# A change to a kernel

A Trainium2 kernel in Tile for eight cores. Each change is traced through the code before it is run; then its result is given, and at the end why.

## The inputs

From the reference program:

~~~python
D_MODEL = 1024
BATCH = 1
SEQ = 4096
DEPTH = 1
CHUNK = 64
EPS = 1e-6
DN_HEADS = 4
DN_HEAD_DIM = 128
DN_WIDTH = DN_HEADS * DN_HEAD_DIM
CONV_K = 4
SW_HEADS = 8
SW_KV_HEADS = 2
SW_GROUP = SW_HEADS // SW_KV_HEADS
SW_HEAD_DIM = 64
SW_WIDTH = SW_HEADS * SW_HEAD_DIM
SW_KV_WIDTH = SW_KV_HEADS * SW_HEAD_DIM
WINDOW = 128
WINDOW_CHUNKS = WINDOW // CHUNK
ROPE_THETA = 10000.0
D_MIX = DN_WIDTH + SW_WIDTH
IN_SPLITS = (DN_WIDTH, DN_WIDTH, DN_WIDTH, DN_WIDTH, DN_HEADS, DN_HEADS,
             SW_WIDTH, SW_KV_WIDTH, SW_KV_WIDTH, SW_WIDTH)
IN_COLS = int(sum(IN_SPLITS))
IN_OFFSETS = [int(o) for o in np.cumsum(IN_SPLITS)[:-1]]
kernel_name = "hybrid_gated_deltanet_swa_sink_sandwich"
_drawn_inputs = setup_float32
def setup_float32(seed: int = 0) -> dict:
    key = jax.random.key(0)
    ks = jax.random.split(key, 12)
    x = jax.random.normal(ks[0], (BATCH, SEQ, D_MODEL), jnp.float32)
    pre_norm_w = 1.0 + 0.05 * jax.random.normal(ks[1], (DEPTH, D_MODEL), jnp.float32)
    w_in = jax.random.normal(ks[2], (DEPTH, D_MODEL, IN_COLS), jnp.float32) * D_MODEL ** -0.5
    conv_w = jax.random.normal(ks[3], (DEPTH, CONV_K, 3 * DN_WIDTH), jnp.float32) * CONV_K ** -0.5
    a_init = jax.random.uniform(ks[4], (DEPTH, DN_HEADS), jnp.float32, 1.0, 16.0)
    dn_a_log = jnp.log(a_init)
    dt = jnp.exp(jax.random.uniform(ks[5], (DEPTH, DN_HEADS), jnp.float32,
                                    np.log(1e-3), np.log(1e-1)))
    dn_dt_bias = dt + jnp.log(-jnp.expm1(-dt))
    dn_out_norm_w = 1.0 + 0.05 * jax.random.normal(ks[6], (DEPTH, DN_HEAD_DIM), jnp.float32)
    sw_sinks = 0.5 * jax.random.normal(ks[7], (DEPTH, SW_HEADS), jnp.float32)
    w_out = jax.random.normal(ks[8], (DEPTH, D_MIX, D_MODEL), jnp.float32) * D_MIX ** -0.5
    post_norm_w = 1.0 + 0.05 * jax.random.normal(ks[9], (DEPTH, D_MODEL), jnp.float32)
    return {"x": x, "pre_norm_w": pre_norm_w, "w_in": w_in, "conv_w": conv_w,
            "dn_a_log": dn_a_log, "dn_dt_bias": dn_dt_bias, "dn_out_norm_w": dn_out_norm_w,
            "sw_sinks": sw_sinks, "w_out": w_out, "post_norm_w": post_norm_w}
def setup_float32(seed=0):
    import zlib
    import numpy as np
    out = dict(_drawn_inputs(seed))
    spreads = {}
    factors = {'sw_sinks': 64.0}
    for name, (base, spread) in spreads.items():
        noise = np.random.default_rng([zlib.crc32(name.encode()), seed]).standard_normal(out[name].shape)
        drawn = base * np.exp(spread * noise) if base else spread * noise
        out[name] = __import__('jax').numpy.asarray(drawn.astype(out[name].dtype))
    for name, factor in factors.items():
        out[name] = (out[name] * factor).astype(out[name].dtype)
    return out
def setup_inputs():
    return {k: jnp.asarray(v).astype(jnp.bfloat16) for k, v in setup_float32(0).items()}
~~~

## The kernel

This version passes the check below.

~~~python
from contextlib import ExitStack
import numpy as np
from concourse import bass, mybir
from concourse.replica_groups import get_cc_xor_peer_info
BF = mybir.dt.bfloat16
F32 = mybir.dt.float32
A = mybir.AluOpType
AF = mybir.ActivationFunctionType
AX = mybir.AxisListType
T = 256
NW = 2
HALO = 64
W0 = 3
D = 1024
NEG = -1.0e30
LEVELS = ((1, 2), (2, 8), (8, 32), (32, 128))
C_Q, C_K, C_V, C_ZA, C_BA, C_QB, C_KB, C_VB, C_ZB = 0, 512, 1024, 1536, 2048, 2056, 2568, 2696, 2824
ALL = [list(range(8))]
def input_shard_spec():
    return {}
def _const_f32():
    i = np.arange(128)
    tri = (i[:, None] <= i[None, :]).astype(np.float32)
    ones = np.ones((128, 128), np.float32)
    return np.concatenate([tri, ones], 1)
def _const_misc():
    i = np.arange(128)
    j, k = i[:, None], i[None, :]
    cols = [np.eye(128), np.where(j > k, NEG, 0.0)]
    for b, big in LEVELS:
        cols.append(((j // big == k // big) & (j // b < k // b)).astype(np.float32))
    rot = np.zeros((64, 64))
    for a in range(32):
        rot[a, a + 32] = -1.0
        rot[a + 32, a] = 1.0
    for g in range(2):
        dup = np.zeros((128, 128))
        dup[g * 64 + (i % 64), i] = 1.0
        r = np.zeros((128, 128))
        r[g * 64:(g + 1) * 64, :] = np.concatenate([rot.T, rot.T], 1)
        cols += [dup, r]
    rf = np.zeros((128, 128))
    rf[:64, :64] = rot.T
    rf[64:, 64:] = rot.T
    cols.append(rf)
    cols.append(np.ones((128, 128)))
    return np.concatenate(cols, 1).astype(np.float32)
def _const_trig():
    pos = np.arange(-HALO, 4096, dtype=np.float64)
    p = np.arange(128) % 32
    ang = (10000.0 ** (-p * 2.0 / 64.0))[:, None] * pos[None, :]
    return np.stack([np.cos(ang), np.sin(ang)], 1).astype(np.float32)
def kernel(tc, ins, outs):
    nc = tc.nc
    with ExitStack() as es:
        _body(tc, nc, es, ins, outs)
def _body(tc, nc, es, ins, outs):
    cst = es.enter_context(tc.sbuf_pool(name="cst", bufs=1))
    wk = es.enter_context(tc.sbuf_pool(name="wk", bufs=1))
    pools = {n: es.enter_context(tc.psum_pool(name="ps" + n, bufs=b)) for n, b in (("A", 3), ("B", 3), ("C", 2))}
    x, w_in = ins["x"], ins["w_in"]
    out = outs[0]
    ACT, DVE, POOL, SP = nc.scalar, nc.vector, nc.gpsimd, nc.sync
    clk = [0.0]
    class _Tensor:
        def _cost(self, o, rows):
            n = 1
            for d in o.shape[1:]:
                n *= d
            clk[0] += max(30.0, n * 0.52) * (4 if rows.dtype == F32 else 1)
        def matmul(self, out_, lhsT, rhs, **kw):
            self._cost(out_, lhsT)
            return nc.tensor.matmul(out_, lhsT=lhsT, rhs=rhs, **kw)
        def transpose(self, out_, in_, identity):
            self._cost(out_, in_)
            return nc.tensor.transpose(out_, in_, identity)
    PE = _Tensor()
    def ptile(shape, dt=F32, tag="A"):
        return pools[tag].tile(shape, dt, name="ps" + tag, tag="ps" + tag)
    def run(*gens):
        live = [[0.0, g_] for g_ in gens]
        for e_ in live:
            e_[0] = clk[0]
        while live:
            pick = next((e_ for e_ in live if e_[0] <= clk[0]), None)
            if pick is None:
                pick = min(live, key=lambda e_: e_[0])
                clk[0] = pick[0]
            try:
                lat = next(pick[1])
                pick[0] = clk[0] + lat
            except StopIteration:
                live.remove(pick)
    def seq(*gens):
        for g_ in gens:
            yield from g_
    flags = set()
    def wait_flag(f):
        while f not in flags:
            yield 300.0
    def set_flag(f):
        flags.add(f)
        yield 0.0
    pid = nc.partition_id()
    NC = T // 64
    groups = {"id": -1, "prev": [], "cur": [], "load": None}
    sets = {0: "natural_log_exp_and_others", 1: "silu_and_others"}
    def _after(late, early):
        tc.add_manual_dep(late.ins, early.ins.name, mybir.DependencyInfo(mybir.DependencyClass.NoSync, mybir.DependencyReason.DATA), reason="act table")
    def act(out_, in_, func, grp=0, **kw):
        G = groups
        if grp != G["id"]:
            G["id"] = grp
            G["prev"], G["cur"] = G["cur"], []
            G["load"] = ACT.preload_act_table_set(sets[grp % 2])
            for p_ in G["prev"]:
                _after(G["load"], p_)
        r_ = ACT.activation(out_, in_, func, **kw)
        _after(r_, G["load"])
        G["cur"].append(r_)
        return r_
    cur = {"g": 0}
    def lx(out_, in_, func, **kw):
        return act(out_, in_, func, grp=cur["g"], **kw)
    def load_x(w):
        t0 = w * 8 * T
        h = wk.tile([64, D], BF, name="xh", bufs=2)
        m = [wk.tile([128, D], BF, name="yo" if w else "xn", bufs=2) for _ in range(T // 128)]
        for t in range(T // 128):
            SP.dma_start(out=m[t][:], in_=x[0, bass.ds(pid * T + (t0 + t * 128), 128), :])
        if w == 0:
            SP.dma_start(out=h[:], in_=x[0, bass.ds((pid * T + (4096 - HALO)) % 4096, HALO), :])
        else:
            SP.dma_start(out=h[:], in_=x[0, bass.ds(pid * T + (t0 - HALO), HALO), :])
        return h, m
    xt = {0: load_x(0)}
    t_f = nc.inline_tensor(_const_f32(), name="c_f32")
    t_m = nc.inline_tensor(_const_misc(), name="c_misc")
    t_t = nc.inline_tensor(_const_trig(), name="c_trig")
    first = np.zeros((8, 128, 1), np.float32)
    first[1:] = 1.0
    t_h = nc.inline_tensor(first, name="c_first")
    fm = np.zeros((8, 1, 128), np.float32)
    fm[0, 0, :64] = NEG
    t_fm = nc.inline_tensor(fm, name="c_fm")
    W = cst.tile([128, 8, 3336], BF, name="W")
    wv = w_in[0].rearrange("(k p) c -> p k c", p=128)
    def load_w(c0, c1):
        SP.dma_start(out=W[:, :, c0:c1], in_=wv[:, :, c0:c1])
    load_w(C_K, C_K + 256)
    load_w(C_K + 256, C_V)
    cf = cst.tile([128, 256], F32, name="cf")
    SP.dma_start(out=cf[:], in_=t_f[:, :])
    tri, ones_f = cf[:, 0:128], cf[:, 128:256]
    nm = 12
    cm = cst.tile([128, nm, 128], BF, name="cm")
    POOL.dma_start(out=cm[:].rearrange("p a b -> p (a b)"), in_=t_m[:, :])
    ident, negm = cm[:, 0, :], cm[:, 1, :]
    lvm = [cm[:, 2 + i, :] for i in range(4)]
    dup = [(cm[:, 6 + 2 * g, :], cm[:, 7 + 2 * g, :]) for g in range(2)]
    rfull = cm[:, 10, :]
    ones_b = cm[:, 11, :]
    hm = cst.tile([64, 1], F32, name="hm")
    SP.dma_start(out=hm[:], in_=t_h[bass.ds(pid, 1), 0:64, :].rearrange("a p f -> p (a f)"))
    fmf = cst.tile([1, 128], F32, name="fmf")
    SP.dma_start(out=fmf[:], in_=t_fm[bass.ds(pid, 1), :, :].rearrange("a p f -> p (a f)"))
    fmb = cst.tile([1, 128], BF, name="fmb")
    DVE.tensor_copy(fmb[:], fmf[:])
    trig = []
    for w in range(NW):
        tb = wk.tile([128, 2, HALO + T], BF, name="trb", bufs=2)
        POOL.dma_start(out=tb[:], in_=t_t[:, :, bass.ds(pid * T + w * 8 * T, HALO + T)])
        trig.append(tb)
    vec = cst.tile([64, 128], BF, name="vec")
    DVE.memset(vec[:], 0)
    SP.dma_start(out=vec[0:8, :], in_=ins["pre_norm_w"][0, :].rearrange("(k p) -> k p", p=128))
    SP.dma_start(out=vec[8:56, :], in_=ins["conv_w"][0, :, :].rearrange("i (c p) -> (i c) p", p=128))
    SP.dma_start(out=vec[56:57, :], in_=ins["dn_out_norm_w"][:, :])
    pv = ptile([128, 64], BF)
    PE.transpose(pv[:], vec[:], ident[0:64, 0:64])
    vecT = cst.tile([128, 64], F32, name="vecT")
    DVE.tensor_copy(vecT[:], pv[:])
    wpre, cw, wn = vecT[:, 0:8], vecT[:, 8:56], vecT[:, 56:57]
    sk = cst.tile([128, 4], BF, name="sk")
    for hh in range(2):
        SP.dma_start(out=sk[hh * 64:(hh + 1) * 64, :], in_=ins["sw_sinks"][0:1, :].rearrange("a (p h) -> a p h", h=2)[0, :, hh].partition_broadcast(64))
    ab = cst.tile([128, 8], BF, name="ab")
    SP.dma_start(out=ab[:, 0:4], in_=ins["dn_a_log"][0, :].partition_broadcast(128))
    SP.dma_start(out=ab[:, 4:8], in_=ins["dn_dt_bias"][0, :].partition_broadcast(128))
    sink = cst.tile([128, 4], F32, name="sink")
    DVE.tensor_copy(sink[:], sk[:])
    dtb = cst.tile([128, 4], F32, name="dtb")
    DVE.tensor_copy(dtb[:], ab[:, 4:8])
    nea = cst.tile([128, 4], F32, name="nea")
    act(nea[:], ab[:, 0:4], AF.Exp, grp=0)
    DVE.tensor_scalar(out=nea[:], in0=nea[:], scalar1=-1.0, scalar2=None, op0=A.mult)
    epc = cst.tile([128, 4], F32, name="epc")
    DVE.memset(epc[:, 0:1], 1e-6)
    DVE.memset(epc[:, 1:2], 1.28e-10)
    DVE.memset(epc[:, 2:3], 1.0)
    eps6, epso, one = epc[:, 0:1], epc[:, 1:2], epc[:, 2:3]
    xt[1] = load_x(1)
    for c0, c1 in ((C_Q, C_K), (C_V, C_ZA), (C_BA, C_BA + 8), (C_ZA, C_BA), (C_ZB, 3336), (C_QB, C_ZB)):
        load_w(c0, c1)
    wpost = cst.tile([128, D], BF, name="wpost")
    SP.dma_start(out=wpost[:], in_=ins["post_norm_w"][0, :].partition_broadcast(128))
    ev = cst.tile([128, 9, 1024], BF, name="ev")
    DVE.memset(ev[:, 0, 0:512], 0)
    qbd = [cst.tile([128, NC, 2, 64], BF, name=f"qbd{i}") for i in range(2)]
    for t_ in qbd:
        DVE.memset(t_[:], 0)
    diag = cst.tile([128, 12, 4, 128], BF, name="diag")
    for ct in (4, 5, 6, 7, 0, 1, 2, 3, 8, 9, 10, 11):
        POOL.tensor_tensor(out=diag[:, ct], in0=ident.unsqueeze(1).to_broadcast([128, 4, 128]),
                           in1=cw.rearrange("p (i c) -> p c i", c=12)[:, ct, :].unsqueeze(2).to_broadcast([128, 4, 128]), op=A.mult)
    def rstd_of(ss, np_, scale):
        l = wk.tile([128, 1], F32, name="rl", bufs=4)
        lx(l[0:np_, :], ss, AF.Ln, scale=scale, bias=eps6[0:np_, :])
        r = wk.tile([128, 1], F32, name="rr", bufs=4)
        lx(r[0:np_, :], l[0:np_, :], AF.Exp, scale=-0.5)
        return r
    st = [dict() for _ in range(NW)]
    def front_x(w):
        S = st[w]
        hT = wk.tile([128, 8, HALO + T], BF, name="hT", bufs=2)
        S["hT"] = hT
        h, m = xt[w]
        for src, np_, off in tuple((m[t][:], 128, HALO + t * 128) for t in range(T // 128)) + ((h[:], 64, 0),):
            junk = wk.tile([128, D], BF, name="snd")
            ss = wk.tile([128, 1], F32, name="ss", bufs=4)
            ACT.activation(junk[0:np_, :], src, AF.Square, accum_out=ss[0:np_, :])
            r = rstd_of(ss[0:np_, :], np_, 1.0 / D)
            if off == 0 and w == 0:
                DVE.tensor_scalar(out=r[0:64, :], in0=r[0:64, :], scalar1=hm[:], scalar2=None, op0=A.mult)
            DVE.tensor_scalar(out=src, in0=src, scalar1=r[0:np_, :], scalar2=None, op0=A.mult)
            p = ptile([128, 8, 128], BF)
            for k in range(8):
                PE.transpose(p[:, k, 0:np_], src[:, k * 128:(k + 1) * 128], ident[0:np_, 0:np_])
            DVE.tensor_tensor(out=hT[:, :, off:off + np_], in0=p[:, :, 0:np_], in1=wpre.unsqueeze(2).to_broadcast([128, 8, np_]), op=A.mult)
    def proj(hT, c0, lo, n, tag="B"):
        p = ptile([128, 512], F32, tag)
        for k in range(8):
            PE.matmul(p[:, 0:n], lhsT=W[:, k, c0:c0 + 128], rhs=hT[:, k, lo:lo + n], start=(k == 0), stop=(k == 7))
        return p
    def front_dn(w, raw):
        S = st[w]
        hT = S["hT"]
        KQ = wk.tile([128, 4, 2, T], BF, name="KQ", bufs=2)
        VT = wk.tile([128, 4, T], BF, name="VT", bufs=2)
        S["KQ"], S["VT"] = KQ, VT
        def conv(item):
            ct, kind, h, xs = item
            pc = ptile([128, 512], F32, "C")
            for i in range(4):
                PE.matmul(pc[:, 0:T], lhsT=diag[:, ct, i, :], rhs=xs[:, i:i + T], start=(i == 0), stop=(i == 3))
            dst = VT[:, h, :] if kind == 2 else KQ[:, h, kind, :]
            if raw:
                (DVE.tensor_copy if h % 2 else ACT.copy)(dst, pc[:, 0:T])
            else:
                lx(dst, pc[:, 0:T], AF.Silu)
        pend = []
        for c0, kind in ((C_K, 0), (C_Q, 1), (C_V, 2)):
            for h in range(4):
                p = proj(hT, c0 + h * 128, HALO - 3, T + 3)
                xs = wk.tile([128, T + 4], BF, name="xs", bufs=3)
                (ACT.copy if h % 2 else DVE.tensor_copy)(xs[:, 0:T + 3], p[:, 0:T + 3])
                pend.append(((c0 + h * 128) // 128, kind, h, xs))
                if len(pend) > 1:
                    conv(pend.pop(0))
                yield 0.0
        conv(pend.pop(0))
        yield 0.0
    def silu_dn(w):
        S = st[w]
        for h in range(4):
            kq = S["KQ"][:, h].rearrange("p a t -> p (a t)")
            lx(kq, kq, AF.Silu)
            yield 700.0
        for h in range(0, 4, 2):
            vt = S["VT"][:, h:h + 2, :]
            lx(vt, vt, AF.Silu)
            yield 700.0
    def front_z(w):
        S = st[w]
        hT = S["hT"]
        za = wk.tile([128, 4, T], BF, name="za", bufs=2)
        zb = wk.tile([128, 4, T], BF, name="zb", bufs=2)
        S["za"], S["zb"] = za, zb
        for c0, z in ((C_ZA, za), (C_ZB, zb)):
            for h in range(4):
                p = proj(hT, c0 + h * 128, HALO, T)
                lx(z[:, h, :], p[:, 0:T], AF.Silu)
                yield 0.0
    def front_sw(w, tag):
        S = st[w]
        hT, tb = S["hT"], trig[w]
        n = HALO + T
        p = proj(hT, C_KB, 0, n, tag)
        kc = wk.tile([128, 2, HALO + T], BF, name="kc", bufs=1)
        for cs in range(2):
            DVE.tensor_tensor(out=kc[:, cs, :], in0=p[:, 0:n], in1=tb[:, cs, :], op=A.mult)
        yield 0.0
        vb = wk.tile([128, NC, 128], BF, name="vb", bufs=2)
        S["vb"] = vb
        p = ptile([128, 512], F32, tag)
        for c in range(NC):
            for k in range(8):
                PE.matmul(p[:, c * 128:(c + 1) * 128], lhsT=hT[:, k, c * 64:c * 64 + 128], rhs=W[:, k, C_VB:C_VB + 128], start=(k == 0), stop=(k == 7))
        ACT.copy(vb[:].rearrange("p c d -> p (c d)"), p[:])
        yield 0.0
        kr = wk.tile([128, 2, HALO + T], BF, name="kr", bufs=2)
        S["kr"] = kr
        for g in range(2):
            d, r = dup[g]
            p = ptile([128, 512], F32, tag)
            PE.matmul(p[:, 0:n], lhsT=d, rhs=kc[:, 0, :], start=True, stop=False)
            PE.matmul(p[:, 0:n], lhsT=r, rhs=kc[:, 1, :], start=False, stop=True)
            ACT.copy(kr[:, g, :], p[:, 0:n])
            yield 0.0
        S["ob"] = wk.tile([128, 4, T], BF, name="ob", bufs=2)
        flags.add(("sw", w))
    def swa_lane(w, lane):
        yield from wait_flag(("sw", w))
        S = st[w]
        hT, tb, kr, vb, zb, ob = S["hT"], trig[w], S["kr"], S["vb"], S["zb"], S["ob"]
        tag = "BC"[lane]
        R = 1800.0
        for p4 in (lane, lane + 2):
            g = p4 // 2
            p = proj(hT, C_QB + p4 * 128, HALO, T, tag)
            qc = wk.tile([128, 2, T], BF, name="qc", bufs=2)
            for cs in range(2):
                DVE.tensor_tensor(out=qc[:, cs, :], in0=p[:, 0:T], in1=tb[:, cs, HALO:HALO + T], op=A.mult)
            yield R
            p2 = ptile([128, T], F32, tag)
            PE.matmul(p2[:], lhsT=ident, rhs=qc[:, 0, :], start=True, stop=False)
            PE.matmul(p2[:], lhsT=rfull, rhs=qc[:, 1, :], start=False, stop=True)
            qb_ = qbd[lane]
            for hh in range(2):
                sl = slice(hh * 64, hh * 64 + 64)
                ACT.copy(qb_[sl, :, hh, :], p2[sl].rearrange("p (c t) -> p c t", t=64))
            yield R
            ps = ptile([128, NC, 128], F32, tag)
            for c in range(NC):
                firstc = w == 0 and c == 0
                PE.matmul(ps[:, c, :], lhsT=qb_[:, c].rearrange("p h t -> p (h t)"), rhs=kr[:, g, c * 64:c * 64 + 128], start=True, stop=not firstc)
                if firstc:
                    PE.matmul(ps[:, c, :], lhsT=ones_b[0:1, :], rhs=fmb[:], start=False, stop=True)
            mx = wk.tile([128, NC], F32, name="mx", bufs=2)
            DVE.tensor_reduce(out=mx[:], in_=ps[:], op=A.max, axis=AX.X)
            skc = sink[:, p4:p4 + 1].to_broadcast([128, NC])
            nmx = wk.tile([128, NC], F32, name="nmx", bufs=2)
            DVE.scalar_tensor_tensor(out=nmx[:], in0=mx[:], scalar=0.125, in1=skc, op0=A.mult, op1=A.max)
            DVE.tensor_scalar(out=nmx[:], in0=nmx[:], scalar1=-1.0, scalar2=None, op0=A.mult)
            yield 600.0
            pe = wk.tile([128, NC, 128], BF, name="pe", bufs=2)
            sm = wk.tile([128, NC], F32, name="sm", bufs=2)
            for c in range(NC):
                lx(pe[:, c, :], ps[:, c, :], AF.Exp, scale=0.125, bias=nmx[:, c:c + 1], accum_out=sm[:, c:c + 1])
            es_ = wk.tile([128, NC], F32, name="es_", bufs=2)
            lx(es_[:], nmx[:], AF.Exp, bias=sink[:, p4:p4 + 1])
            yield 600.0
            DVE.tensor_tensor(out=es_[:], in0=es_[:], in1=sm[:], op=A.add)
            ri = wk.tile([128, NC], F32, name="ri", bufs=2)
            DVE.reciprocal(ri[:], es_[:])
            POOL.tensor_tensor(out=pe[:], in0=pe[:], in1=ri[:].unsqueeze(2).to_broadcast([128, NC, 128]), op=A.mult)
            yield 3000.0
            pt = ptile([128, NC, 2, 64], BF, tag)
            for c in range(NC):
                PE.transpose(pt[:, c].rearrange("p h t -> p (h t)"), pe[:, c, :], ident)
            pT = wk.tile([128, NC, 2, 64], BF, name="pT", bufs=2)
            ACT.copy(pT[:].rearrange("p a h t -> p (a h t)"), pt[:].rearrange("p a h t -> p (a h t)"))
            yield R
            for hh in range(2):
                po = ptile([128, NC, 64], F32, tag)
                sl = slice(hh * 64, hh * 64 + 64)
                for c in range(NC):
                    PE.matmul(po[sl, c, :], lhsT=vb[:, c, g * 64:(g + 1) * 64], rhs=pT[:, c, hh, :], start=True, stop=True)
                DVE.tensor_tensor(out=ob[sl, p4, :].rearrange("p (c t) -> p c t", t=64), in0=po[sl], in1=zb[sl, p4, :].rearrange("p (c t) -> p c t", t=64), op=A.mult)
            yield 0.0
    NU = T // 128
    NT = 4 * NU
    def dn_gates(w):
        S = st[w]
        hT, KQ = S["hT"], S["KQ"]
        ksq = wk.tile([128, 4, T], BF, name="um", bufs=2)
        qsq = wk.tile([128, 4, T], BF, name="qsq", bufs=2)
        S["qsq"] = qsq
        DVE.tensor_tensor(out=ksq[:], in0=KQ[:, :, 0], in1=KQ[:, :, 0], op=A.mult)
        pm = ptile([128, 64])
        for u in range(NU):
            for k in range(8):
                PE.matmul(pm[:, u * 8:u * 8 + 8], lhsT=hT[:, k, HALO + u * 128:HALO + (u + 1) * 128], rhs=W[:, k, C_BA:C_BA + 8], start=(k == 0), stop=(k == 7))
        yield 0.0
        ps = ptile([128, 64])
        for h in range(4):
            for u in range(NU):
                PE.matmul(ps[:, h * NU + u:h * NU + u + 1], lhsT=ksq[:, h, u * 128:(u + 1) * 128], rhs=ones_b[:, 0:1], start=True, stop=True)
        z = wk.tile([128, 2, 4, NU], F32, name="z")
        pmv = pm[:, 0:8 * NU].rearrange("p (u a h) -> p a h u", u=NU, a=2)
        DVE.tensor_tensor(out=z[:, 0], in0=pmv[:, 1], in1=dtb[:].unsqueeze(2).to_broadcast([128, 4, NU]), op=A.add)
        DVE.tensor_scalar(out=z[:, 1], in0=pmv[:, 0], scalar1=-1.0, scalar2=None, op0=A.mult)
        e = wk.tile([128, 2, 4, NU], F32, name="e")
        DVE.scalar_tensor_tensor(out=e[:], in0=z[:], scalar=-1.0, in1=z[:], op0=A.mult, op1=A.max)
        lx(e[:], e[:], AF.Exp, scale=-1.0)
        lx(e[:], e[:], AF.Ln, bias=one)
        sp = wk.tile([128, 2, 4, NU], F32, name="sp")
        DVE.scalar_tensor_tensor(out=sp[:], in0=z[:], scalar=0.0, in1=e[:], op0=A.max, op1=A.add)
        g = wk.tile([128, 4, NU], F32, name="g")
        DVE.tensor_tensor(out=g[:], in0=sp[:, 0], in1=nea[:].unsqueeze(2).to_broadcast([128, 4, NU]), op=A.mult)
        ls = wk.tile([128, NT], F32, name="ls")
        lx(ls[:], ps[:, 0:NT], AF.Ln, bias=eps6)
        lc = wk.tile([128, NT], F32, name="lc")
        DVE.tensor_tensor(out=lc[:], in0=sp[:, 1].rearrange("p h u -> p (h u)"), in1=ls[:], op=A.add)
        vs = wk.tile([128, NT], F32, name="vs")
        lx(vs[:], ls[:], AF.Exp, scale=0.5)
        yield 3500.0
        pg = ptile([128, 64])
        gf = g[:].rearrange("p h u -> p (h u)")
        PE.matmul(pg[:, 0:NT], lhsT=tri, rhs=gf, start=True, stop=True)
        PE.matmul(pg[:, 32:32 + NT], lhsT=ones_f, rhs=gf, start=True, stop=True)
        eG = wk.tile([128, NT], F32, name="eG")
        lx(eG[:], pg[:, 0:NT], AF.Exp)
        gl = wk.tile([128, NT], F32, name="gl")
        lx(gl[:], pg[:, 32:32 + NT], AF.Exp)
        bj = wk.tile([128, NT], F32, name="bj")
        DVE.tensor_tensor(out=bj[:], in0=pg[:, 0:NT], in1=lc[:], op=A.add)
        DVE.tensor_scalar(out=bj[:], in0=bj[:], scalar1=-1.0, scalar2=None, op0=A.mult)
        ct = wk.tile([128, NT], F32, name="ct")
        DVE.tensor_tensor(out=ct[:], in0=pg[:, 32:32 + NT], in1=bj[:], op=A.add)
        lx(ct[:], ct[:], AF.Exp)
        for h in range(4):
            POOL.tensor_tensor(out=qsq[:, h], in0=KQ[:, h, 1], in1=KQ[:, h, 1], op=A.mult)
        yield 0.0
        S.update(g=g, vs=vs, eG=eG, gl=gl, bj=bj, ct=ct)
    def dn_tok(w):
        S = st[w]
        KQ, VT = S["KQ"], S["VT"]
        pk = ptile([128, NT, 128], BF)
        pv_ = ptile([128, NT, 128], BF)
        for h in range(4):
            for u in range(NU):
                PE.transpose(pk[:, h * NU + u, :], KQ[:, h, 0, u * 128:(u + 1) * 128], ident)
        yield 0.0
        for h in range(4):
            for u in range(NU):
                PE.transpose(pv_[:, h * NU + u, :], VT[:, h, u * 128:(u + 1) * 128], ident)
        ke = wk.tile([128, NT, 128], BF, name="ke", bufs=1)
        kt = wk.tile([128, NT, 128], BF, name="kt")
        vp = wk.tile([128, NT, 128], BF, name="vp")
        def bc(t):
            return t[:].unsqueeze(2).to_broadcast([128, NT, 128])
        DVE.tensor_tensor(out=ke[:], in0=pk[:], in1=bc(S["eG"]), op=A.mult)
        DVE.tensor_tensor(out=kt[:], in0=pk[:], in1=bc(S["ct"]), op=A.mult)
        DVE.tensor_tensor(out=vp[:], in0=pv_[:], in1=bc(S["vs"]), op=A.mult)
        S.update(ke=ke, kt=kt, vp=vp)
        yield 0.0
    def dn_intra(w):
        S = st[w]
        KQ, g, bj = S["KQ"], S["g"], S["bj"]
        EG = wk.tile([128, NT, 128], BF, name="EG")
        DC = wk.tile([128, NT, 128], BF, name="DC", bufs=1)
        UK = wk.tile([128, NT, 128], BF, name="UK")
        UQ = wk.tile([128, NT, 128], BF, name="UQ")
        qe = EG
        S.update(UK=UK, UQ=UQ, qe=qe)
        gf = g[:].rearrange("p h u -> p (h u)")
        for q in range(NT // 4):
            pg = ptile([128, 4, 128])
            for j in range(4):
                n = q * 4 + j
                PE.matmul(pg[:, j, :], lhsT=gf[:, n:n + 1].to_broadcast([128, 128]), rhs=tri, start=(j == 0), stop=True, skip_group_check=True)
            lx(EG[:, q * 4:q * 4 + 4, :], pg[:], AF.Exp)
            yield 800.0
            PE.matmul(pg[:], lhsT=ident, rhs=negm.unsqueeze(1).to_broadcast([128, 4, 128]), start=False, stop=True, skip_group_check=True)
            for j in range(4):
                n = q * 4 + j
                lx(DC[:, n, :], pg[:, j, :], AF.Exp, bias=bj[:, n:n + 1])
            yield 0.0
        flags.add(("intra", w))
        for n2 in range(NT // 2):
            pk = ptile([128, 2, 2, 128])
            for j in range(2):
                h, u = divmod(n2 * 2 + j, NU)
                us = slice(u * 128, (u + 1) * 128)
                PE.matmul(pk[:, j], lhsT=KQ[:, h, 0, us], rhs=KQ[:, h, :, us], start=True, stop=True)
            for a, ua in enumerate((UK, UQ)):
                DVE.tensor_tensor(out=ua[:, n2 * 2:n2 * 2 + 2, :], in0=pk[:, :, a], in1=DC[:, n2 * 2:n2 * 2 + 2, :], op=A.mult)
            yield 0.0
        for h in range(4):
            DVE.tensor_tensor(out=qe[:, h * NU:(h + 1) * NU, :], in0=KQ[:, h, 1, :].rearrange("p (u t) -> p u t", t=128), in1=EG[:, h * NU:(h + 1) * NU, :], op=A.mult)
    def dn_inv(w):
        S = st[w]
        UK = S["UK"]
        V = [None] * (NT // 4)
        VTr = [None] * (NT // 4)
        Um = []
        def mkum(l):
            um = wk.tile([128, NT, 128], BF, name="um", bufs=2)
            eng = POOL if l else DVE
            eng.tensor_tensor(out=um[:], in0=UK[:], in1=lvm[l].unsqueeze(1).to_broadcast([128, NT, 128]), op=A.mult)
            Um.append(um)
        mkum(0)
        mkum(1)
        ib = ident.unsqueeze(1).to_broadcast([128, 4, 128])
        def mm4(lhs, rhs):
            p = ptile([128, 4, 128])
            for j in range(4):
                PE.matmul(p[:, j, :], lhsT=lhs(j), rhs=rhs(j), start=True, stop=True)
            return p
        def newt():
            return wk.tile([128, 4, 128], BF, name="vv", bufs=8)
        for q in range(NT // 4):
            s = slice(q * 4, q * 4 + 4)
            v = newt()
            DVE.tensor_tensor(out=v[:], in0=ib, in1=Um[0][:, s, :], op=A.subtract)
            p = mm4(lambda j: Um[0][:, q * 4 + j, :], lambda j: ident)
            vt = newt()
            DVE.tensor_tensor(out=vt[:], in0=ib, in1=p[:], op=A.subtract)
            V[q], VTr[q] = v, vt
            yield 0.0
        for l in range(1, 4):
            if l > 1:
                mkum(l)
            NQ = range(NT // 4)
            xn, zc = [None] * len(NQ), list(V)
            for q in NQ:
                p = mm4(lambda j: Um[l][:, q * 4 + j, :], lambda j: VTr[q][:, j, :])
                xn[q] = newt()
                ACT.mul(xn[q][:], p[:], -1.0)
                yield 350.0
            for _ in range(3):
                for q in NQ:
                    p = mm4(lambda j: xn[q][:, j, :], lambda j: zc[q][:, j, :])
                    zn = newt()
                    DVE.tensor_tensor(out=zn[:], in0=p[:], in1=V[q][:], op=A.add)
                    zc[q] = zn
                    yield 350.0
            for q in NQ:
                V[q] = zc[q]
                if l < 3:
                    pt = ptile([128, 4, 128], BF)
                    for j in range(4):
                        PE.transpose(pt[:, j, :], zc[q][:, j, :], ident)
                    vt = newt()
                    ACT.copy(vt[:], pt[:])
                    VTr[q] = vt
                    yield 350.0
        S["V"] = V
        kcn = []
        for q in range(NT // 4):
            p = mm4(lambda j: S["ke"][:, q * 4 + j, :], lambda j: V[q][:, j, :])
            kc = wk.tile([128, 4, 128], BF, name="kcn", bufs=2)
            ACT.mul(kc[:], p[:], -1.0)
            kcn.append(kc)
            yield 0.0
        S["kcn"] = kcn
    def dn_scan(w):
        S = st[w]
        V, kcn, vp, kt, UQ, qe, gl = (S[k] for k in ("V", "kcn", "vp", "kt", "UQ", "qe", "gl"))
        ol = wk.tile([128, 4, T], BF, name="ol", bufs=2)
        qf = wk.tile([128, 4, T], BF, name="qf", bufs=2)
        snd = wk.tile([128, 2, 4, 128], BF, name="snd")
        S.update(ol=ol, qf=qf, snd=snd)
        SP_ = [None] * 4
        for u in range(NU):
            wts = [None] * 4
            for h in range(4):
                n = h * NU + u
                q, j = divmod(n, 4)
                us = slice(u * 128, (u + 1) * 128)
                sp = SP_[h]
                pw = ptile([128, 2, 128])
                if u == 0:
                    PE.matmul(pw[:, 0, :], lhsT=V[q][:, j, :], rhs=vp[:, n, :], start=True, stop=True)
                    PE.matmul(pw[:, 1, :], lhsT=kcn[q][:, j, :], rhs=ident, start=True, stop=True)
                else:
                    PE.matmul(pw[:, 0, :], lhsT=V[q][:, j, :], rhs=vp[:, n, :], start=True, stop=False)
                    PE.matmul(pw[:, 0, :], lhsT=kcn[q][:, j, :], rhs=sp[:, 0, :], start=False, stop=True)
                    PE.matmul(pw[:, 1, :], lhsT=kcn[q][:, j, :], rhs=sp[:, 1, :], start=True, stop=True)
                wt = wk.tile([128, 2, 128], BF, name="wt", bufs=5)
                ACT.copy(wt[:], pw[:])
                wts[h] = wt
                yield 200.0
            for h in range(4):
                n = h * NU + u
                us = slice(u * 128, (u + 1) * 128)
                sp, wt = SP_[h], wts[h]
                pq = ptile([128, 2, 128])
                for a in range(2):
                    lhs = None if (u == 0 and a == 0) else (ident if u == 0 else sp[:, a, :])
                    if lhs is not None:
                        PE.matmul(pq[:, a, :], lhsT=lhs, rhs=qe[:, n, :], start=True, stop=False)
                    PE.matmul(pq[:, a, :], lhsT=wt[:, a, :], rhs=UQ[:, n, :], start=lhs is None, stop=True)
                ACT.copy(ol[:, h, us], pq[:, 0, :])
                ACT.copy(qf[:, h, us], pq[:, 1, :])
                pn = ptile([128, 2, 128])
                PE.matmul(pn[:], lhsT=kt[:, n, :], rhs=wt[:], start=True, stop=True)
                sn = wk.tile([128, 2, 128], BF, name="sn", bufs=5)
                if u == 0:
                    DVE.tensor_copy(sn[:, 0, :], pn[:, 0, :])
                    DVE.scalar_tensor_tensor(out=sn[:, 1, :], in0=ident, scalar=gl[:, n:n + 1], in1=pn[:, 1, :], op0=A.mult, op1=A.add)
                else:
                    DVE.scalar_tensor_tensor(out=sn[:], in0=sp[:], scalar=gl[:, n:n + 1], in1=pn[:], op0=A.mult, op1=A.add)
                SP_[h] = sn
                yield 200.0
        pt = ptile([128, 4, 128], BF)
        for h in range(4):
            PE.transpose(pt[:, h, :], SP_[h][:, 1, :], ident)
            POOL.tensor_copy(snd[:, 0, h, :], SP_[h][:, 0, :])
        ACT.copy(snd[:, 1], pt[:])
    def exchange(w):
        S = st[w]
        with tc.collective(replica_groups=ALL, shared_outs=[ev[:, 1:9, :]], sems=1) as cc:
            (recv,) = cc.sems
            inc = cc.remote_dma_broadcast_einops(ev[:, 1:9, :], S["snd"][:].rearrange("p a h e -> p (a h e)"), remote_sem=recv, repeat="R p f -> S p R f")
            cc.wait_inc(recv, inc, acquire=[ev[:, 1:9, :]])
    def chain(w, tag="B"):
        S = st[w]
        for r in range(8):
            p = ptile([128, 512], F32, tag)
            PE.matmul(p[:], lhsT=ident, rhs=ev[:, r + 1, 0:512], start=True, stop=True, skip_group_check=True)
            for h in range(4):
                hs = slice(h * 128, (h + 1) * 128)
                PE.matmul(p[:, hs], lhsT=ev[:, r + 1, 512 + h * 128:512 + (h + 1) * 128], rhs=ev[:, r, hs], start=False, stop=True, skip_group_check=True)
            ACT.copy(ev[:, r + 1, 0:512], p[:])
            yield 900.0
        si = wk.tile([128, 4, 128], BF, name="si")
        DVE.tensor_copy(si[:].rearrange("p h e -> p (h e)"), ev[:, bass.ds(pid, 1), 0:512].rearrange("p a f -> p (a f)"))
        if w + 1 < NW:
            POOL.tensor_copy(ev[:, 0, 0:512], ev[:, 8, 0:512])
        S["si"] = si
    def dn_out(w, tag="B"):
        S = st[w]
        ol, qf, si, za, qsq = (S[k] for k in ("ol", "qf", "si", "za", "qsq"))
        oa = wk.tile([128, 4, T], BF, name="oa")
        S["oa"] = oa
        for hp in range(2):
            hs = slice(hp * 2, hp * 2 + 2)
            p = ptile([128, 2, T], F32, tag)
            for j in range(2):
                PE.matmul(p[:, j, :], lhsT=si[:, hp * 2 + j, :], rhs=qf[:, hp * 2 + j, :], start=True, stop=True)
            o = wk.tile([128, 2, T], BF, name="o")
            DVE.tensor_tensor(out=o[:], in0=p[:], in1=ol[:, hs, :], op=A.add)
            o2 = wk.tile([128, 2, T], BF, name="o2")
            ACT.activation(o2[:], o[:], AF.Square, scale=float(128.0 ** -0.5))
            DVE.scalar_tensor_tensor(out=o2[:], in0=qsq[:, hs, :], scalar=1.28e-4, in1=o2[:], op0=A.mult, op1=A.add)
            yield 1800.0
            pr = ptile([128, 2, T], F32, tag)
            PE.matmul(pr[:], lhsT=ones_b, rhs=o2[:], start=True, stop=True)
            lx(pr[:], pr[:], AF.Ln, bias=epso)
            rs = wk.tile([128, 2, T], BF, name="rs")
            lx(rs[:], pr[:], AF.Exp, scale=-0.5)
            DVE.scalar_tensor_tensor(out=o[:], in0=o[:], scalar=wn, in1=rs[:], op0=A.mult, op1=A.mult)
            DVE.tensor_tensor(out=oa[:, hs, :], in0=o[:], in1=za[:, hs, :], op=A.mult)
            yield 0.0
    def outproj(w, tag="B"):
        S = st[w]
        oa, ob = S["oa"], S["ob"]
        for t in range(NU):
            ts_ = slice(t * 128, (t + 1) * 128)
            xr = wk.tile([128, D], BF, name="xn", bufs=2)
            ACT.dma_start(out=xr[:], in_=x[0, bass.ds(pid * T + (w * 8 * T + t * 128), 128), :])
            yo = wk.tile([128, D], BF, name="yo", bufs=2)
            ps = []
            ss = wk.tile([128, 2], F32, name="ss2", bufs=4)
            for c in range(2):
                p = ptile([128, 512], F32, tag)
                for k in range(8):
                    src = ob if k >= 4 else oa
                    PE.matmul(p[:], lhsT=src[:, k % 4, ts_], rhs=W[:, k, c * 512:(c + 1) * 512], start=(k == 0), stop=(k == 7))
                ACT.activation(yo[:, c * 512:(c + 1) * 512], p[:], AF.Square, accum_out=ss[:, c:c + 1])
                ps.append(p)
                yield 0.0
            s1 = wk.tile([128, 1], F32, name="s1", bufs=4)
            DVE.tensor_tensor(out=s1[:], in0=ss[:, 0:1], in1=ss[:, 1:2], op=A.add)
            r = rstd_of(s1[:], 128, 1.0 / D)
            for c in range(2):
                cs = slice(c * 512, (c + 1) * 512)
                DVE.scalar_tensor_tensor(out=yo[:, cs], in0=ps[c][:], scalar=r[:], in1=wpost[:, cs], op0=A.mult, op1=A.mult)
                DVE.tensor_tensor(out=yo[:, cs], in0=yo[:, cs], in1=xr[:, cs], op=A.add)
            emit_out(w, t, yo)
            yield 0.0
    eo = nc.dram_tensor("eo_land", [NW * NU, 8, 128, D], BF)
    def emit_out(w, t, yo):
        land = eo[w * NU + t]
        with tc.collective(replica_groups=ALL, shared_outs=[land], sems=1, stream="out", alternate_barrier_sems=True) as cc:
            (recv,) = cc.sems
            for arm in tc.SwitchCoreId([mybir.EngineType.Pool, mybir.EngineType.SP], n=512):
                r = arm.logical % 8
                if r:
                    pi = get_cc_xor_peer_info(arm.logical, r, node_id_4=arm.node_id_4)
                    cc.remote_dma(land[r], yo[:], remote_sem=recv, pid=pi.peer_pid, routing_id=pi.peer_routing_id, dma_engine_mask=pi.peer_dma_mask)
                else:
                    cc.wait_entry_barrier(synchronizes=[])
                    tot = sum(get_cc_xor_peer_info(arm.logical + q, q, node_id_4=arm.node_id_4).peer_dma_mask.bit_count() for q in range(1, 8))
                    cc.wait_inc(recv, tot, acquire=[land])
                    for q in range(8):
                        t0 = w * 8 * T + q * T + t * 128
                        SP.dma_start(out=out[0, t0:t0 + 128, :], in_=yo[:] if q == 0 else land[q])
    def dn_mid(w):
        yield from dn_gates(w)
        yield from dn_tok(w)
        yield from dn_intra(w)
        yield from dn_inv(w)
        yield from dn_scan(w)
        exchange(w)
    def grp(k):
        cur["g"] = k
        yield 0.0
    def tail0():
        yield 9000.0
        yield from dn_out(0, "B")
        yield from outproj(0, "B")
    front_x(0)
    front_x(1)
    cur["g"] = 1
    run(front_dn(0, False))
    cur["g"] = 2
    run(dn_mid(0), seq(front_dn(1, True), wait_flag(("intra", 0)), grp(3), silu_dn(1), front_z(0), front_z(1)))
    SP.dma_start(out=W[:, :, 0:D], in_=ins["w_out"][0].rearrange("(k p) c -> p k c", p=128))
    cur["g"] = 4
    run(chain(0, "B"))
    run(dn_mid(1), seq(front_sw(0, "B"), swa_lane(0, 0), tail0()), swa_lane(0, 1))
    run(seq(front_sw(1, "C"), swa_lane(1, 0)), swa_lane(1, 1))
    run(chain(1, "A"))
    run(dn_out(1, "A"))
    run(outproj(1, "B"))
~~~

## The check

Each version is built for the chip and then run in the instruction-level simulator with its race detector on. The run must end, and the outputs must be finite and agree with the reference within bounds. A version can fail by a data race, a semaphore race, a deadlock, NaN or inf, wrong values, a read of memory that it has not written, or a refusal by the build. The simulator fills memory that was never written with NaN and refuses most reads of bytes that still belong to an earlier tile. Tile gives a tile its slot at its first write; tiles of one tag take their slots in the order in which the code first writes them, while other ready work may be reordered; a deadlock over slots is found when the kernel is built.

## Change 1, to the kernel above

~~~diff
--- before.py
+++ after.py
@@ -378,6 +378,7 @@
                     PE.matmul(po[sl, c, :], lhsT=vb[:, c, g * 64:(g + 1) * 64], rhs=pT[:, c, hh, :], start=True, stop=True)
                 DVE.tensor_tensor(out=ob[sl, p4, :].rearrange("p (c t) -> p c t", t=64), in0=po[sl], in1=zb[sl, p4, :].rearrange("p (c t) -> p c t", t=64), op=A.mult)
             yield 0.0
+        flags.add(("lane", w, lane))
     NU = T // 128
     NT = 4 * NU
     def dn_gates(w):
@@ -630,6 +631,7 @@
         if w + 1 < NW:
             POOL.tensor_copy(ev[:, 0, 0:512], ev[:, 8, 0:512])
         S["si"] = si
+        flags.add(f"chain{w}")
     def dn_out(w, tag="B"):
         S = st[w]
         ol, qf, si, za, qsq = (S[k] for k in ("ol", "qf", "si", "za", "qsq"))
@@ -704,12 +706,18 @@
         yield from dn_intra(w)
         yield from dn_inv(w)
         yield from dn_scan(w)
+        if w:
+            yield from wait_flag(f"chain{w - 1}")
         exchange(w)
+    def delay(t):
+        yield t
     def grp(k):
         cur["g"] = k
         yield 0.0
     def tail0():
-        yield 9000.0
+        yield from wait_flag("chain0")
+        yield from wait_flag(("lane", 0, 0))
+        yield from wait_flag(("lane", 0, 1))
         yield from dn_out(0, "B")
         yield from outproj(0, "B")
     front_x(0)
@@ -720,8 +728,7 @@
     run(dn_mid(0), seq(front_dn(1, True), wait_flag(("intra", 0)), grp(3), silu_dn(1), front_z(0), front_z(1)))
     SP.dma_start(out=W[:, :, 0:D], in_=ins["w_out"][0].rearrange("(k p) c -> p k c", p=128))
     cur["g"] = 4
-    run(chain(0, "B"))
-    run(dn_mid(1), seq(front_sw(0, "B"), swa_lane(0, 0), tail0()), swa_lane(0, 1))
+    run(dn_mid(1), seq(front_sw(0, "B"), swa_lane(0, 0), tail0()), seq(delay(7000.0), chain(0, "C"), swa_lane(0, 1)))
     run(seq(front_sw(1, "C"), swa_lane(1, 0)), swa_lane(1, 1))
     run(chain(1, "A"))
     run(dn_out(1, "A"))
~~~

### Trace

1. The diff by hunk.
- `swa_lane`: adds `flags.add(("lane", w, lane))` after the `p4` loop. It is a Python set entry; no instruction.
- `chain`: adds `flags.add(f"chain{w}")` after `S["si"] = si`. No instruction.
- `dn_mid`: for `w == 1`, waits for `"chain0"` before `exchange(1)`, which touches `ev[:, 1:9, :]`, `snd` and one receive semaphore.
- New `delay(t)`, a single yield.
- `tail0`: the 9000 yield becomes three flag waits, ahead of `dn_out(0,"B")` and `outproj(0,"B")`.
- Driver: `run(chain(0,"B"))` goes. `chain(0,"C")` joins the third generator after `delay(7000.0)` and before `swa_lane(0,1)`. This touches PSUM tag C, `ev` and `si`.

2. Can the tracing itself spin for ever? `run` picks any generator with time at or below `clk[0]`, otherwise the minimum, and sets `clk[0]` to it. A waiter yields 300.0 and so moves ahead of the clock each time.
- Generator 3 starts with 7000, then eight trips of `yield 900.0`, then sets `chain0`. It waits for nothing before that.
- It then enters `swa_lane(0,1)`, which waits for `("sw", 0)`. That is set by `front_sw(0)`, first in generator 2, which waits for nothing.
- Generator 2 then runs lane 0, which sets `("lane",0,0)`, and `tail0`, which needs `chain0` and `("lane",0,1)`, both from generator 3.
- Generator 1 needs `chain0` only.
Generator 3 never needs `tail0` or `dn_mid(1)`, so the wait graph is acyclic. The flag spellings match: `f"chain{w - 1}"` with w=1 is `"chain0"`, and the tuples agree with `("lane", 0, 0)` and `("lane", 0, 1)`.

3. Names read. `delay` is defined in `_body` before the call. `flags` is defined before `swa_lane` and `chain`. `dn_out(0)` looks up `S["si"]` on its first step, after `chain0` is set, and the flag follows `S["si"] = si`. `qf`, `ol`, `za` and `qsq` of window 0 come from `dn_mid(0)` and `front_z(0)`, both drained by the previous `run`. `outproj(0)` reads `ob` in all four `p4` columns: lane 0 writes 0 and 2, lane 1 writes 1 and 3. Both lane flags are awaited, so each column's writer is traced before its reader.

4. `ev`: can exchange 1 land rows while chain 0 still uses them? Chain 0, trip r=0, reads `ev[:, 1, ...]` and `ev[:, 0, 0:512]`, then writes `ev[:, 1, 0:512]`. Trip 4 reads rows 5 and 4 and writes 5. Trip 7 reads rows 8 and 7 and writes 8. Then DVE reads row `pid`, and POOL copies row 8 to row 0. The flag comes after all of these, so every access is traced before `exchange(1)`.

That collective declares `shared_outs=[ev[:, 1:9, :]]`. The local accesses therefore precede it in the tracked order, and its entry readiness covers the declared rows. Without the new wait in `dn_mid`, the order would depend on the clock model; `yield from wait_flag(f"chain{w - 1}")` fixes it. Row 0 lies outside the landed range and is next read in `chain(1)`, traced after the POOL copy.

5. Receive and barrier semaphores of the two exchanges. Could a core announce readiness for exchange 1 while a peer still waits on the barrier of exchange 0? Readiness follows chain 0's accesses, which follow `cc.wait_inc(recv, inc, acquire=...)` of exchange 0. That full count includes data from every peer, and a peer sends only after its own entry barrier. So the peer has passed barrier 0, and the argument needs only chain 0 traced between the exchanges, as in step 4.

6. Interleaving with `emit_out`. The two emits of window 0 use `stream="out"` with alternating barrier semaphores, and their order among the four emits stays (0,0), (0,1), (1,0), (1,1). The point where `exchange(1)` is traced relative to them may move. Is a cross-core cycle possible? The tracing does not depend on the core, so all eight programs share one order.
- `exchange(1)` needs chain 0 and scan 1 on each core.
- The emits need chain 0, both lanes and `outproj(0)`.
Neither needs the other's result, and chain 0 needs only exchange 0, traced earlier. No cycle appears in either order.

7. PSUM. The pools hold 3+3+2 = 8 banks. `ptile([128, 512], F32, "C")` is 2048 bytes, one bank. Earlier tenants of C are the conv tiles, all traced before. Chain holds one C tile at a time: eight matmul groups, each copied out by ACT in the same trip. Lane 1 starts only after chain ends, so C never has chain and lane tiles interleaved in trace order. Lane 1 itself holds one tile across yields (`ps`) and makes `po` twice in one step, with each read at once. Two slots suffice. `tail0` on B starts after lane 0 has finished, and `outproj` holds two of the three.

8. The chain's accumulation in a C bank. The first matmul has `start=True` over all 512 columns; the four others have `start=False` on 128-column parts. The Trainium skill's page on PSUM says the starting matmul clears written bits over its bank on the quadrants it writes. It covers all 128 partitions and all 512 columns, so the later ones accumulate on fresh values. The bank belongs to this tile alone until the ACT copy, so interleaved `dn_mid` matmuls in A cannot disturb the bits.

9. SBUF slots shared by the lanes: `qc`, `mx`, `nmx`, `pe`, `sm`, `es_`, `ri`, `pT`, two each. Lane 1 now starts later, so phases differ. Could one lane create two `pe` tiles while the other keeps one live?
- A `pe` lives from the exponentials to the transposes, across yields of 600 and 3000.
- Consecutive `pe` tiles of one lane are separated by a full iteration's yields: 1800 after `qc`, 1800 after `qb_`, 600, 600, 3000 and 1800, about 9600 plus matmul cost.
The other lane's 3600 ends first. Each lane has only two trips, and a lane finishing its transposes frees the older slot before the third request. `pT`, alive for 1800, and `nmx`, alive for 600, are shorter still. No slot is requested ahead of the trace of its previous readers.

10. Single-slot tags. `si`: written in chain 0, read in `dn_out(0)`, rewritten in `chain(1)` after that `run` has drained. `oa`, `o`, `o2` and `rs` are used by `dn_out(0)`, then `dn_out(1)`. `snd`: exchange 0 reads it and scan 1 rewrites it. Previously chain 0 lay wholly between; now scan 1 could be traced nearer. The remote send is an accessor of the tile `S["snd"]`, so its slot release includes it; the sending code within the builder is not printed. `xn` and `yo` in `outproj(0)` follow `front_x(1)`.

11. PE stall. Chain 0's first matmul waits for exchange 0's data, and `dn_mid(1)` work behind it on the PE queue stalls with it. Exchange 0 was traced earlier and needs only scan 0, so the stall ends.

12. Activation tables. `cur["g"]` is 4 throughout; 4 % 2 = 0 selects the exp/ln set. Lanes, gates, `dn_out` and `rstd_of` use Exp and Ln; `zb` and `za` were silued under group 3. Chain uses only a copy. No activation meets the wrong set.

13. Weighing. The riskiest new access is exchange 1's remote landing in `ev[:, 1:9, :]` against the now concurrent chain 0. It is closed by `yield from wait_flag(f"chain{w - 1}")` together with the position of `flags.add(f"chain{w}")` after chain's last access. The reads of `ob` and `si` are closed by the three waits in `tail0`. The residual doubt is the collective's unprinted handling. The forecast is a pass.

Verdict before the run: it passes the check (chance of passing: 88 in 100).

### Result

The version passed the check.

## Why change 1 passed

A near version read memory that it had not written, or went out of bounds:

~~~text
concourse.bass_interp.WorkerFailure: Worker process crashed during simulation: 1 (exit code 1), 2 (exit code 1), 3 (exit code 1), 4 (exit code 1), 5 (exit code 1), 6 (exit code 1), 7 (exit code 1), 8 (exit code 1)
Worker 1 raised RuntimeError: Attempt to read data for sbuf tensor ob_1573 (id: 191) accessed memory that's uninitialized
(The other workers' errors are in this exception's `raised`, and on stderr.)
~~~

From that version to this one:

~~~diff
--- before.py
+++ after.py
@@ -379,4 +379,5 @@
                 DVE.tensor_tensor(out=ob[sl, p4, :].rearrange("p (c t) -> p c t", t=64), in0=po[sl], in1=zb[sl, p4, :].rearrange("p (c t) -> p c t", t=64), op=A.mult)
             yield 0.0
+        flags.add(("lane", w, lane))
     NU = T // 128
     NT = 4 * NU
@@ -716,4 +717,6 @@
     def tail0():
         yield from wait_flag("chain0")
+        yield from wait_flag(("lane", 0, 0))
+        yield from wait_flag(("lane", 0, 1))
         yield from dn_out(0, "B")
         yield from outproj(0, "B")
~~~

The easiest place to break is `ob` of window 0. `swa_lane` fills it one `p4` column at a time: lane 0 writes columns 0 and 2, lane 1 writes 1 and 3. `outproj(0)` reads all four through `src[:, k % 4, ts_]` for k from 4 to 7.

Tile orders a read after a write only when the write is traced first, so the generator order decides. The change moves lane 1 behind `delay(7000.0)` and `chain(0, "C")`, while `tail0` stays behind lane 0 in another generator. `chain0` becomes true before lane 1 begins, so that flag says nothing about lane 1's columns.

The near version waited for `chain0` alone and stopped with `sbuf tensor ob_1573` uninitialized. It lacked `flags.add(("lane", w, lane))` and the two lane waits in `tail0`; the read is `outproj(0)` on a lane 1 column. The message names the tensor and not the instruction, but in the code only `outproj` reads `ob`, `outproj(1)` is traced after both lanes of window 1, and lane 0's columns are traced before `tail0`. With `yield from wait_flag(("lane", 0, 1))` all `ob` writes are traced before `outproj(0)`. The rule comes from the code and the message; no skill page decides it.

The other new order, chain 0 against the landing of exchange 1 in `ev[:, 1:9, :]`, is held by `yield from wait_flag(f"chain{w - 1}")`. No run without that line is shown.

On a chip. No chip run of this version is shown, and a pass in the simulator leaves that open.

The trace in hindsight. The forecast was right. Step 3 decided it: two lanes, two columns each, both flags awaited. Step 13 ranked the `ev` landing as riskiest, whereas the near run failed on `ob`; step 13 does list the waits that close it.

Step 10's "`xn` and `yo` in `outproj(0)` follow `front_x(1)`" is true but brief: it tests only `front_x` and not the later sends of `yo` in `emit_out`. Step 9's "about 9600" recounts as 1800 + 1800 + 600 + 600 + 3000 + 1800 = 9600, correct.

Steps 4 and 10 rested on builder code for the collective that is not printed. The pass settles their doubts for the simulator, along with step 7's slots and step 6's emit order.

To carry over. When a generator that writes part of a tile is delayed behind other work, check that every reader of the whole tile is traced after each of its writers, by the generator order or by a flag from that writer, since a flag set before a writer begins does not cover it.
